# A change to a kernel

A Trainium2 kernel in raw Bass. Each change is traced through the code before it is run; then its result is given, and at the end why.

## The inputs

From the reference program:

~~~python
D_MODEL = 1024
BATCH = 1
SEQ = 512
DEPTH = 2
GRID_W = 64
CTX_LEN = 256
HEAD_DIM = 64
NA_HEADS = 4
NA_ROWS = 8
NA_COLS = 16
MLA_HEADS = 4
MLA_Q_LORA = 256
MLA_KV_LORA = 192
MLA_NOPE = 64
MLA_ROPE = 32
MLA_V = 64
SG_GROUPS = 4
SG_CHUNK = 128
SG_WIDTH = 256
GQA_HEADS = 4
GQA_KV_HEADS = 2
N_BRANCH = 4
BRANCH_WIDTH = 256
FFN_DIM = 2816
CONV_WIDTH = 3
Q_BLOCK = 128
ROPE_THETA = 10000.0
EPS = 1e-6
NEG_INF = -1e30
NA_IN = 3 * NA_HEADS * HEAD_DIM
MLA_IN = MLA_Q_LORA + MLA_KV_LORA + MLA_ROPE
SG_IN = 2 * SG_WIDTH
GQA_IN = (GQA_HEADS + 2 * GQA_KV_HEADS) * HEAD_DIM
IN_WIDTH = NA_IN + MLA_IN + SG_IN + GQA_IN
kernel_name = "hybrid_natten_mla_gmlp_gqa_diffusion_block"
~~~

The reference program's inputs, by name, type and shape:

~~~text
x: float32 [1, 512, 1024]
c: float32 [1, 1024]
ctx: float32 [1, 256, 1024]
c_ctx: float32 [1024]
w_ada: float32 [2, 1024, 6144]
b_ada: float32 [2, 6144]
w_in: float32 [2, 1024, 2272]
na_q_norm: float32 [2, 64]
na_k_norm: float32 [2, 64]
na_rpb: float32 [2, 4, 15, 31]
mla_cq_norm: float32 [2, 256]
mla_ckv_norm: float32 [2, 192]
mla_w_uq: float32 [2, 256, 384]
mla_w_ukv: float32 [2, 192, 512]
mla_q_norm: float32 [2, 96]
mla_k_norm: float32 [2, 96]
sg_v_norm: float32 [2, 256]
sg_w_s: float32 [2, 4, 128, 128]
sg_b_s: float32 [2, 4, 128]
gqa_q_norm: float32 [2, 64]
gqa_k_norm: float32 [2, 64]
w_branch: float32 [2, 4, 256, 1024]
w_gate: float32 [2, 4, 1024, 1024]
b_gate: float32 [2, 4, 1024]
w_out: float32 [2, 1024, 1024]
w_up: float32 [2, 1024, 5632]
conv_w: float32 [2, 3, 5632]
conv_b: float32 [2, 5632]
w_down: float32 [2, 2816, 1024]
~~~

## The kernel

This version passes the check below. Parts that the changes do not touch are left out, as marked.

~~~python
from contextlib import ExitStack
import concourse.bass as bass
from concourse import mybir
F32 = mybir.dt.float32
F32R = mybir.dt.float32r
ALU = mybir.AluOpType
ACT = mybir.ActivationFunctionType
AX = mybir.AxisListType
P = 128
D = 1024
KT = D // P
SEQ, CTX = 512, 256
T = SEQ + CTX
DEPTH = 2
# ... lines 15 to 18 left out
GROUPS = (8, 8, 6)
# ... lines 20 to 82 left out
                return k0 + c, n - c
            c -= n
def units(l):
    out = []
    for kind in ("mla", "gs", "na"):
        for p, heads in enumerate(((0, 3), (1, 2)) if kind == "gs" else ((0, 1), (2, 3))):
            for j in range(SEQ // P):
                if kind == "na":
                    k0, n, tc = NA_WIN[j]
                    out.append(Unit(kind, p, heads, j * P, [(SEQ, CTX), (k0, n)], tc))
                else:
                    out.append(Unit(kind, p, heads, j * P, [(0, T)], None))
            if width(l) == T:
                for j in range(CTX // P):
                    out.append(Unit(kind, p, heads, SEQ + j * P, [(SEQ, CTX)], None))
    return out
def units_until(kind, l):
    return max(u for u, x in enumerate(units(l)) if x.kind == kind) + 1
def stores_before(us, u):
    return sum(x.stores for x in us[:u])
def groups_before(us, u):
    return sum(len(x.groups) for x in us[:u])
def on_dve(x, g):
    return x.kind != "na" and g == 1
def copies_before(us, u, dve):
    return sum(on_dve(x, g) == dve for x in us[:u] for g in range(len(x.groups)))
def bank_turns(us):
    turns = []
    for u, x in enumerate(us):
        turns += [("tr", u, g) for g in range(len(x.groups))]
        if u:
            turns.append(("out", u - 1, 0))
    return turns + [("out", len(us) - 1, 0)]
class Tile:
    def __init__(self, name, visit, w, last=True, rows=P):
        self.name, self.visit, self.w, self.last, self.rows = name, visit, w, last, rows
def in_tiles(l):
    w = width(l)
    return [Tile("ckv0", 0, T), Tile("ckv1", 1, T, rows=96), Tile("gk", 2, T), Tile("cq0", 3, w), Tile("cq1", 4, w),
            Tile("gq0", 5, w), Tile("gq1", 6, w), Tile("uk0", 7, T, last=False), Tile("uk1", 7, T), Tile("nk0", 8, T),
            Tile("nk1", 9, T), Tile("uq0", 12, w, last=False), Tile("uq1", 12, w), Tile("nq0", 13, w),
            Tile("nq1", 14, w), Tile("uq2", 15, w, last=False), Tile("uq3", 15, w)]
def turn(t):
    return t if t <= 10 else t + 2
NV_TURNS = (11, 12)
class Item:
    def __init__(self, to, src, rows, w, gain, idx=0, rope=None, z=None):
        self.to, self.src, self.rows, self.w, self.gain, self.idx, self.rope = to, src, rows, w, gain, idx, rope
        self.z = len(src) if z is None else z
def items(l):
    w = width(l)
    at = {x.name: t for t, x in enumerate(in_tiles(l))}
    def mk(h):
        return Item("mk", [(at["uk%d" % h], 0, P, M_64)], (0, P), T, C_MK2, 2 * h, z=2)
    def mq(h):
        return Item("mq", [(at["uq%d" % h], 0, P, M_MLA)], (0, P), w, C_MQ, h, rope=2)
    def gq(t):
        return Item("gq", [(at["gq%d" % t], 0, P, M_64)], (0, P), w, C_GQ, t, rope=0)
    def nq(t):
        return Item("nq", [(at["nq%d" % t], 0, P, M_64)], (0, P), w, C_NAQ, t, z=len(segs(w)))
    def nk(t):
        return Item("nk", [(at["nk%d" % t], 0, P, M_64)], (0, P), T, C_NAK, t, z=2)
    return [Item("ckv", [(at["ckv0"], 0, P, M_192), (at["ckv1"], 0, HD, M_192)], (0, P), T, C_CKV),
            Item("kr", [(at["ckv1"], 64, 96, M_MLA)], (64, 96), T, C_MK, rope=2),
            Item("gk", [(at["gk"], 0, P, M_64)], (0, P), T, C_GK, 0, rope=0),
            Item("cq", [(at["cq0"], 0, P, M_256), (at["cq1"], 0, P, M_256)], (0, P), w, C_CQ),
            gq(0), gq(1), mk(0), mk(1), nk(0), nk(1), mq(0), mq(1), nq(0), nq(1), mq(2), mq(3)]
def events():
    g, s = (lambda t: ("gemm", t)), (lambda i: ("stat", i))
    return [g(0), g(1), s(0), g(2), s(1), g(3), s(2), g(4), s(3), g(5), s(4), g(6), g(7), g(8), s(5), s(6), g(9),
# ... lines 153 to 159 stand in the diff
    return max(i for i, x in enumerate(its) if any(src[0] == t for src in x.src))
def in_counts(l):
    its = items(l)
    n_rope = sum(i.rope is not None for i in its)
    return dict(sq=len(in_tiles(l)), sq_pair=sum(len(i.src) == 2 for i in its),
                sq_lo=sum(two_passes(l, i) for i in its), ss=len(its), y0=len(its), y_sq=len(its), newton=2 * len(its),
                in_raw=len(in_tiles(l)), in_zn=sum(i.z for i in its), in_hi=4, in_lo=4, rope_shuf=n_rope,
                rope_step=3 * n_rope, kr_copy=3, sub_gemm=3, nv_copy=4, nv_tr=2, nv_store=2, tok_copy=3, sg_u=2, sg_act=1,
                sg_sq=width(l) // P, sg_y0=1, sg_step=4, sg_vn=width(l) // P, sg_mix=2, sg_add=2, sg_o=2, sg_hi=2,
                sg_lo=2)
def att_counts(l):
    us = units(l)
    n, g, tables = len(us), groups_before(us, len(us)), sum(x.table is not None for x in us)
    return dict(scores=n, s_max=n, s_exp=2 * n, s_rinv=n, s_tr=g, s_pt=copies_before(us, n, False),
                s_pu=copies_before(us, n, True), s_pv=n, s_out=n, s_mul=n, s_hi=stores_before(us, n),
                s_lo=stores_before(us, n), s_tab=2 * tables, s_top=tables)
def norm_counts():
    return dict(sq=KT + 2, sq_sum=KT - 1, out_half=2, ss=2, y0=2, y_sq=2, newton=4, norm_u=2 * KT, norm_hi=2 * KT,
                norm_lo=2 * KT)
def first_norm_counts():
    return dict(sq=KT, y0=1, y_sq=1, newton=2, norm_u=2 * KT, norm_hi=2 * KT, norm_lo=2 * KT)
FIRST_LOADS = (("scale", 0), ("scale", 1), ("x", 0), ("scale", 2), ("x", 1), ("scale", 3), ("x", 2), ("scale", 4),
               ("x", 3), ("scale", 5), ("scale", 6), ("scale", 7), ("shift", 0), ("w", 0), ("shift", 1), ("w", 1),
               ("shift", 2), ("shift", 3), ("shift", 4), ("shift", 5), ("shift", 6), ("shift", 7))
SHIFT_BATCHES = ((0, 2), (2, 4), (4, 8))
def shift_batch(j):
    return next(b for b, (j0, j1) in enumerate(SHIFT_BATCHES) if j < j1)
E7_BEHIND = {T: 4, SEQ: 2}
SPLIT_BEHIND = {T: 1, SEQ: 0}
MERGE_COUNTS = dict(sub_gemm=3 * KT, br_copy=NBR * KT, gate_sig=NBR * KT, gate_mul=NBR * KT,
                    gate_add=(NBR - 1) * KT, y_hi=KT, y_lo=KT)
def up_counts(w, n):
    return dict(up_lin=2 * n, up_tap=(2 * len(segs(w)) - 1) * 2 * n, up_conv=2 * n, up_act=n, up_mul=n, up_hi=n,
                up_lo=n)
def hybrid_backbone_kernel(nc, x_in, cc_in, cb_in, w_ada, w_mod, w_all, par, sg_gain, sg_ws, sg_bs, bias_na, mask_na,
                           adab_in, mats_in, rope_in, out):
    x_spill = nc.dram_tensor("x_spill", (P, KT * T), F32, kind="Internal").ap()
    es = ExitStack()
    with es:
        def sb(name, shape, dt=F32):
            return es.enter_context(nc.sbuf_tensor(name, shape, dt))
        def sem(name):
            return es.enter_context(nc.semaphore(name))
        XY = sb("XY", [P, KT * T])
        H_hi, H_lo = sb("H_hi", [P, KT, T], F32R), sb("H_lo", [P, KT, T], F32R)
        f_at = -(-nc.sbuf_base // 32) * 32
        F_hi, F_lo = sb("F_hi", [P, KT, T], F32R), sb("F_lo", [P, KT, T], F32R)
        FA = nc.alloc_sbuf_tensor_at("FA", [P, 2 * KT, T], F32, offset=f_at)
        W_st = sb("W_st", [P, 2, BW])
        W_hi, W_lo = sb("W_hi", [P, 2, BW], F32R), sb("W_lo", [P, 2, BW], F32R)
        RA = sb("RA", [P, 7680])
        tm_at = -(-nc.sbuf_base // 32) * 32
        TM = sb("TM", [P, 5, T])
        TMR = nc.alloc_sbuf_tensor_at("TMR", [P, 2, T], F32R, offset=tm_at)
        PAR, MOD = sb("PAR", [P, N_PAR]), sb("MOD", [P, 2, ADA_T + ADA_1])
        CC, ADAB = sb("CC", [P, KT, 2]), sb("ADAB", [P, DEPTH * ADA_T])
        SGX = sb("SGX", [P, 1024])
        MT = sb("MT", [P, 6, P])
        MTR = sb("MTR", [P, len(ROUNDED), P], F32R)
        ROPE = sb("ROPE", [P, 4, SEQ])
        SM = sb("SM", [P, 64])
        PS = es.enter_context(nc.psum_tensor("PS", [P, 4096], F32))
        X3 = XY[:, :].rearrange("p (k t) -> p k t", k=KT)
        TAB = XY[:, 0:NHEAD * NAW].rearrange("p (h n) -> p h n", h=NHEAD)
        SGG, MASK = SGX[:, 0:256], SGX[:, 0:NAW]
        SGW = SGX[:, 256:768].rearrange("p (h n) -> p h n", h=NHEAD)
        SGB = SGX[:, 768:1024].rearrange("p (h n) -> p h n", h=2)
        TMA = TM[:, :, :].rearrange("p a t -> p (a t)")
        PB = [[XY[:, 3840 + T * i:3840 + T * (i + 1)] for i in range(2)], [XY[:, 5376:5376 + T], TM[:, 4, :]]]
        PT = [TMA[:, 2 * T * i:2 * T * (i + 1)] for i in range(2)]
# ... lines 230 to 238 left out
        RAW = [TM[:, 2, :], TM[:, 3, :], XY[:, 2 * T:3 * T], XY[:, 3 * T:4 * T]]
# ... lines 240 to 311 left out
        S = {n: sem(n) for n in SIGNALS}
        w_loaded = [sem("w_loaded0"), sem("w_loaded1")]
# ... lines 314 to 338 left out
        def _(sp):
# ... lines 340 to 347 left out
            for what, j in FIRST_LOADS:
                if what == "scale":
                    sp.dma_start(SCALE_W[j], w_mod[SC1 + j]).then_inc(scale_loaded[j], 16)
                elif what == "shift":
                    sp.dma_start(SHIFT_W[j], w_ada[j]).then_inc(shift_loaded[j], 16)
                elif what == "x":
# ... lines 354 to 357 left out
            for l in range(DEPTH):
                b0 = B_LAYER * l
                for v, stored in enumerate(IN_BLOCKS):
                    if b0 + v >= 2:
                        load(b0 + v, (b0 + v) % 2, B_LAYER_STORED * l + stored)
                for v, stored in enumerate(MERGE_HEAD):
# ... lines 364 to 370 left out
            last = KT * (DEPTH * len(GROUPS) - 1) + 2 * (DEPTH - 1)
            for m in range(KT):
                sp.wait_ge(S["down_add"], last + m + 1)
# ... lines 374 to 452 left out
        def _(pe):
# ... lines 454 to 461 left out
            def gemm(pi, w, slot, terms):
                n = len(terms)
                for s0, sn in segs(w)[::-1] if pi % 2 else segs(w):
                    for k, (c, r, m, hi, lo) in enumerate(terms):
                        for q, (x, y) in enumerate(((W_hi, hi), (W_hi, lo), (W_lo, hi))):
# ... lines 467 to 469 left out
            def gemm_k(pi, w, slot, k, n, hi, lo):
                for s0, sn in segs(w):
                    for q, (x, y) in enumerate(((W_hi, hi), (W_hi, lo), (W_lo, hi))):
# ... lines 473 to 475 left out
            def two_early_tiles(w, b, p):
                n_hi, n_lo = base["norm_hi"] - 2 * KT, base["norm_lo"] - 2 * KT
                for h, (s0, sn) in enumerate(halves(w)):
                    lag = KT if h == 0 else 3
                    for step in range(KT + lag):
                        for t, k in ((0, step), (1, step - lag)):
# ... lines 482 to 488 left out
                            for q, (x, y) in enumerate(((W_hi, H_hi), (W_hi, H_lo), (W_lo, H_hi))):
# ... lines 490 to 497 left out
            def f_terms(cols, first, rows=(P, P), m=P):
                return [(c, rows[k % 2], m, F_hi[:, first + k, :], F_lo[:, first + k, :]) for k, c in enumerate(cols)]
# ... lines 500 to 557 left out
            def statistic(l, its, i):
                it = its[i]
                tile, _, _, mat = it.src[0]
                if len(it.src) == 2:
                    pe.wait_ge(S["sq_pair"], base["sq_pair"] + sum(len(x.src) == 2 for x in its[:i]) + 1)
# ... lines 563 to 570 left out
                for s0, sn in segs(it.w):
                    if two_passes(l, it):
                        m = MTR[0:r, ROUNDED.index(mat), :]
# ... lines 574 to 578 left out
            def in_stage(l, ph):
                tiles, its, b0 = in_tiles(l), items(l), done[0]
# ... lines 581 to 588 left out
                def part(pi, w, slot, terms, k0, k1):
                    for k in range(k0, k1):
                        c, r, m, hi, lo = terms[k]
                        for s0, sn in segs(w):
                            for q, (x, y) in enumerate(((W_hi, hi), (W_hi, lo), (W_lo, hi))):
# ... lines 594 to 599 left out
                def free_pair(p):
# ... lines 601 to 603 left out
                    t = next(t for t in range(len(tiles)) if turn(t) == p - 3)
                    pe.wait_ge(S["in_raw"], base["in_raw"] + t + 1)
                def value_tiles(due):
                    for p in NV_TURNS:
                        free_pair(p)
                    for g in range(2):
                        b = b0 + V_NV + g
                        have_block(b)
                        for m in range(2):
                            for kk in range(4):
                                k = 4 * g + kk
                                c = 256 * kk + P * m
                                for s0, sn in segs(T):
                                    for q, (x, y) in enumerate(((W_hi, H_hi), (W_hi, H_lo), (W_lo, H_hi))):
# ... lines 618 to 622 left out
                def with_statistics(p, x, terms, due):
                    k = 0
                    for n, i in enumerate(due):
                        stop = ((3 if len(due) == 2 else 7) if two_passes(l, its[i]) else
                                (2 if len(due) == 2 else 4 if len(its[i].src) == 2 else 3)) if n == 0 else 7
                        part(p % 3, x.w, (b0 + x.visit) % 2, terms, k, stop)
                        k = stop
                        statistic(l, its, i)
                    part(p % 3, x.w, (b0 + x.visit) % 2, terms, k, len(terms)).then_inc(
                        S["block_done" if x.last else "sub_gemm"], 1)
                due = []
                for what, t in events()[2:]:
                    if what == "stat":
                        due.append(t)
                        continue
                    if what == "values":
                        value_tiles(due)
                    elif what == "gates":
# ... lines 641 to 643 left out
                    else:
                        x = tiles[t]
                        have_block(b0 + x.visit)
# ... lines 647 to 653 left out
                def su_tile(pi, visit):
                    have_block(b0 + visit)
                    gemm(pi, width(l), (b0 + visit) % 2, H_TERMS).then_inc(S["block_done"], 1)
                def nv_transposes(at, tbs):
                    for n, (tb, m) in enumerate((tb, m) for tb in tbs for m in range(2)):
# ... lines 659 to 713 left out
            def attention(l):
# ... lines 715 to 738 left out
                def my_bank(*turn):
                    t = turns.index(turn)
                    if t >= 2:
                        what, u, g = turns[t - 2]
                        if what == "out":
# ... lines 744 to 759 left out
                def values(u):
# ... lines 761 to 765 left out
                    for t in range(nk):
                        kt = us[u].column(P * t)[0] // P
                        for i, h in enumerate(us[u].heads):
# ... lines 769 to 772 left out
                    for i, h in enumerate(us[u].heads):
# ... lines 774 to 795 left out
            def merge(l, ph):
                w, b0 = width(l), done[0]
                def branches(i, u, b):
                    have_block(i * 10 + b)
                    for r in range(NBR):
                        wait(pe, "br_copy", i * 8 + (base["br_copy"] + NBR * u + r - 1))
                        gemm(2 + r % 2, w, b % 2, f_terms([256 * r, 256 * r + P], 2 * r)).then_inc(
                            S["sub_gemm" if r < NBR - 1 else "block_done"], 1)
                def gate(i, u, r, b):
                    have_block(i * 10 + b)
                    wait(pe, "gate_sig", i * 8 + (base["gate_sig"] + NBR * u + r - 1))
                    gemm(r % 2, w, b % 2, H_TERMS).then_inc(S["block_done"], 1)
# ... lines 808 to 824 left out
            def out_tiles(w, k_tiles, free, made, pair_read, tail=False):
# ... lines 826 to 838 left out
                def body(i, _):
                    for u in range(2):
# ... lines 841 to 844 left out
                        gemm(u, w, (b0 + u) % 2, f_terms([P * k for k in range(k_tiles)], 0)).then_inc(
# ... lines 846 to 851 left out
                for h, (s0, sn) in enumerate(halves(w)):
                    for t in (KT - 2, KT - 1):
# ... lines 854 to 856 left out
                        for k in range(k_tiles):
                            for q, (x, y) in enumerate(((W_hi, F_hi), (W_hi, F_lo), (W_lo, F_hi))):
# ... lines 859 to 866 left out
            def ffn(l):
                w = width(l)
                for g, n in enumerate(GROUPS):
# ... lines 870 to 872 left out
                    def body(i, _):
                        for u in range(4):
# ... lines 875 to 880 left out
                            gemm((u + 2) % 4, w, (b0 + u) % 2, H_TERMS).then_inc(S["block_done"], 1)
# ... lines 882 to 904 left out
        def _(act):
# ... lines 906 to 912 left out
            def used(i, per, b, stop=False):
                act.wait_ge(S["block_done"], i * per + (b + 1))
                if not stop:
                    split_hi(None, b % 2, i * (8 * per) + 16 * ((b + 2) // 2 + 1))
# ... lines 917 to 932 left out
                act.wait_ge(S["norm_u"], base["norm_u"] + KT * h + k + 1)
                op(H_hi[:, k, s0:s0 + sn], NU[k % 3][:, s0:s0 + sn], ACT.Identity,
                   bias=MOD[:, stream(s0), sh + k:sh + k + 1]).then_inc(S["norm_hi"], 1)
            def load_root_table():
                op(SM[:, 57:58], EPSB, ACT.Abs_reciprocal_sqrt)
            def first_norm():
                for k in range(KT):
                    square_of_x(k)
                act.wait_ge(S["eps_set"], 1)
                load_root_table()
                act.wait_ge(S["const_loaded"], 16)
                for m in range(len(ROUNDED)):
                    op(MTR[:, m, :], MT[:, ROUNDED[m], :], ACT.Copy).then_inc(S["mats_r"], 1)
                act.wait_ge(S["sq_pass"], KT)
                op(NY0, pair(3, T), ACT.Abs_reciprocal_sqrt, bias=EPSB).then_inc(S["y0"], 1)
                act.wait_ge(S["y0"], 1)
                op(NRT, NY0, ACT.Square).then_inc(S["y_sq"], 1)
                split_hi(0, 0, 16)
                for j in range(2):
                    shift_row(j)
                split_hi(1, 1, 16)
                for j in range(2, 4):
                    shift_row(j)
                for k in range(KT):
                    for h, (s0, sn) in enumerate(halves(T)):
                        act.wait_ge(S["norm_u"], 2 * k + h + 1)
                        act.wait_ge(S["sh_add"], 2 * shift_batch(k) + 2)
                        op(H_hi[:, k, s0:s0 + sn], NU[k % 3][:, s0:s0 + sn], ACT.Identity,
                           bias=MOD[:, stream(s0), SH1 + k:SH1 + k + 1]).then_inc(S["norm_hi"], 1)
                    if k in (1, 2):
                        for j in range(2 * k + 2, 2 * k + 4):
                            shift_row(j)
                base.advance(**first_norm_counts())
            def in_stage(l, ph):
                begin(act, ph, "pe", "dve")
                wait(act, "x_spilled", 16 * l)
                tiles, its, b0, w = in_tiles(l), items(l), done[0], width(l)
                subs = n_hi = 0
                def square(t):
                    if t >= 2:
                        act.wait_ge(S["ss"], base["ss"] + last_item(its, t - 2) + 1)
                    r, n = tiles[t].rows, tiles[t].w
                    if any(two_passes(l, it) and it.src[0][0] == t for it in its):
                        op(SQ_HI[t % 2][0:r, 0:n], RAW[t % 4][0:r, 0:n], ACT.Square)
                    op(SQ[t % 2][0:r, 0:n], RAW[t % 4][0:r, 0:n], ACT.Square).then_inc(S["sq"], 1)
                split = [src[0] for it in its if it.to in ("cq", "ckv") for src in it.src]
                def compressed_hi(i):
                    nonlocal n_hi
                    for q, (tile, s0, s1, _) in enumerate(its[i].src):
                        n_hi += 1
                        act.wait_ge(S["in_zn"], base["in_zn"] + z_after(its, i - 1) + q + 1)
                        op(F_hi[s0:s1, 1 + n_hi, 0:its[i].w], RAW[tile % 4][s0:s1, 0:its[i].w], ACT.Copy
                           ).then_inc(S["in_hi"], 1)
                later = behind_root = None
                for what, t in events():
                    if what == "values":
                        used(0, 0, b0 + V_NV)
                        act.wait_ge(S["block_done"], b0 + V_NV + 2)
                        for m in range(2):
                            v = pair(NV_TURNS[m] % 3)
                            op(colmajor(NVF[m][:, 0:SEQ]), rowmajor(v[:, 0:SEQ]), ACT.Copy).then_inc(S["nv_copy"], 1)
                            op(NVF[m][:, SEQ:T], v[:, SEQ:T], ACT.Copy).then_inc(S["nv_copy"], 1)
                            if m == 0:
                                used(0, 0, b0 + V_NV + 1)
                        continue
                    if what == "gates":
                        act.wait_ge(S["block_done"], b0 + V_SU0 + 1)
                        act.wait_ge(S["in_zn"], base["in_zn"] + z_after(its, 13))
                        op(SU[:, 0, 0:w], pair(1, w), ACT.Copy).then_inc(S["sg_u"], 1)
                        used(0, 0, b0 + V_SU0)
# ... lines 1003 to 1009 stand in the diff
                            act.wait_ge(S["block_done"], b0 + x.visit + 1)
                        else:
                            subs += 1
                            act.wait_ge(S["sub_gemm"], base["sub_gemm"] + subs)
                        if t >= 4:
                            act.wait_ge(S["in_zn"], base["in_zn"] + z_after(its, last_item(its, t - 4)))
                        if t - 4 in split:
                            act.wait_ge(S["in_lo"], base["in_lo"] + split.index(t - 4) + 1)
                        op(RAW[t % 4][0:x.rows, 0:x.w], pair(turn(t) % 3)[0:x.rows, 0:x.w], ACT.Copy
                           ).then_inc(S["in_raw"], 1)
                        act.wait_ge(S["in_raw"], base["in_raw"] + t + 1)
                        if x.name == "uq3" and l:
                            behind_root = t
                        elif x.name in ("gq1", "nq1") and not split_first:
                            used(0, 0, b0 + x.visit)
                            square(t)
                        else:
                            square(t)
                            if x.last and not split_first:
                                used(0, 0, b0 + x.visit)
                        if later is not None:
                            compressed_hi(later)
                            later = None
                        if x.name == "gq1":
                            act.wait_ge(S["rope_step"], base["rope_step"] + 3)
                            for h in range(1, NHEAD):
                                op(MK[h][64:96, :], MK[0][64:96, :], ACT.Copy).then_inc(S["kr_copy"], 1)
                        continue
                    it = its[t]
                    r0, r1 = it.rows
                    act.wait_ge(S["ss"], base["ss"] + t + 1)
                    y, r = Y0[t % 2][r0:r1, 0:it.w], RT[r0:r1, 0:it.w]
                    wait(act, "newton", base["newton"] + 2 * (t - 1) if t >= 2 else 0)
                    op(y, pair(3)[r0:r1, 0:it.w], ACT.Abs_reciprocal_sqrt, bias=EPSB[r0:r1, :]
                       ).then_inc(S["y0"], 1)
                    act.wait_ge(S["y0"], base["y0"] + t + 1)
                    if t:
                        act.wait_ge(S["in_zn"], base["in_zn"] + z_after(its, t - 1))
                    op(r, y, ACT.Square).then_inc(S["y_sq"], 1)
                    if it.to == "cq" and l:
                        later = t
                    elif it.to in ("cq", "ckv"):
                        compressed_hi(t)
                    if behind_root is not None:
                        square(behind_root)
                        used(0, 0, b0 + tiles[behind_root].visit)
                        behind_root = None
                def store_nv(n, tbs):
                    act.wait_ge(S["nv_tr"], base["nv_tr"] + n + 1)
                    op(NV[:, tbs[0]:tbs[1], :].rearrange("p a b -> p (a b)"),
                       PS[:, 3072:3072 + 256 * (tbs[1] - tbs[0])], ACT.Copy).then_inc(S["nv_store"], 1)
                used(0, 0, b0 + V_TOK)
                store_nv(0, (0, 4))
                used(0, 0, b0 + V_TOK + 1)
                used(0, 0, b0 + V_TOK + 2)
                store_nv(1, (4, 6))
                act.wait_ge(S["block_done"], b0 + V_TOK + 4)
                op(GV[:, :, :], BANKS[:, :, 0:P], ACT.Copy).then_inc(S["tok_copy"], 1)
                act.wait_ge(S["in_zn"], base["in_zn"] + z_after(its, 99))
                op(SV[:, 0:w // P, :], BANKS[:, 0:w // P, P:P + 256], ACT.Gelu_apprx_tanh).then_inc(S["tok_copy"], 1)
                op(SU[:, 0, 0:w], SU[:, 0, 0:w], ACT.Gelu_apprx_tanh).then_inc(S["sg_act"], 1)
                used(0, 0, b0 + V_TOK + 3)
                n_ch = w // P
                act.wait_ge(S["tok_copy"], base["tok_copy"] + 2)
                for n in range(n_ch):
                    op(TM[:, n // 3, 256 * (n % 3):256 * (n % 3) + 256], SV[:, n, :], ACT.Square,
                       accum_out=SM[:, n:n + 1]).then_inc(S["sg_sq"], 1)
                act.wait_ge(S["sg_sq"], base["sg_sq"] + n_ch)
                op(SM[:, 8:8 + n_ch], SM[:, 0:n_ch], ACT.Abs_reciprocal_sqrt, scale=1.0 / 256, bias=EPSB
                   ).then_inc(S["sg_y0"], 1)
                act.wait_ge(S["block_done"], b0 + V_SU1 + 1)
                op(SU[:, 1, 0:w], pair(3, w), ACT.Gelu_apprx_tanh).then_inc(S["sg_u"], 1)
                act.wait_ge(S["block_done"], b0 + V_MV + 1)
                op(MV[:, :, :].rearrange("p a b -> p (a b)"), PS[:, 1536:3072], ACT.Copy).then_inc(S["tok_copy"], 1)
                done[0] = b0 + B_IN
            def attention(l):
                us, turns, w = units(l), bank_turns(units(l)), width(l)
                def exp(u, i):
                    n, e = us[u].n, 2 * (u % 2) + i
                    act.wait_ge(S["s_max"], base["s_max"] + u + 1)
                    if u >= 2:
                        act.wait_ge(S["s_tr"], base["s_tr"] + groups_before(us, u - 1))
                    op(PB[u % 2][i][:, 0:n], score_set(u, n)[:, i, :], ACT.Exp, bias=SM[:, 32 + e:33 + e],
                       accum_out=SM[:, 40 + e:41 + e]).then_inc(S["s_exp"], 1)
                def store_hi(u):
                    act.wait_ge(S["s_mul"], base["s_mul"] + u + 1)
                    for o, x in f_pairs(F_hi, us[u], OUT[:, 0:P]):
                        op(o, x, ACT.Copy).then_inc(S["s_hi"], 1)
                def copy_pt(u, g):
                    first, stop = us[u].groups[g]
                    act.wait_ge(S["s_tr"], base["s_tr"] + groups_before(us, u) + g + 1)
                    wait(act, "s_pv", base["s_pv"] + u - 1 if u >= 2 else 0)
                    op(PT[u % 2][:, P * first:P * stop], bank(6 + turns.index(("tr", u, g)) % 2)[:, 0:P * (stop - first)],
                       ACT.Copy).then_inc(S["s_pt"], 1)
                exp(0, 0)
                exp(0, 1)
                for u in range(len(us)):
                    if len(us[u].groups) == 1 and u + 1 < len(us):
                        exp(u + 1, 0)
                        exp(u + 1, 1)
                        store_hi(u - 2)
                        copy_pt(u, 0)
                        continue
                    copy_pt(u, 0)
                    later = us[u].kind != "na"
                    if u >= 2 and not later:
                        store_hi(u - 2)
                    if u + 1 < len(us):
                        exp(u + 1, 0)
                    if u >= 2 and later:
                        store_hi(u - 2)
                    if len(us[u].groups) > 1 and not on_dve(us[u], 1):
                        copy_pt(u, 1)
                    if u + 1 < len(us):
                        exp(u + 1, 1)
                    for g in range(2, len(us[u].groups)):
                        copy_pt(u, g)
                    if u == 0:
                        for g in range(2):
                            act.wait_ge(S["sg_o"], base["sg_o"] + g + 1)
                            op(F_hi[:, 4 + g, 0:w], SU[:, g, 0:w], ACT.Copy).then_inc(S["sg_hi"], 1)
                        used(0, 0, done[0] - 2)
                        used(0, 0, done[0] - 1)
# ... lines 1133 to 1136 left out
            def merge(l, ph):
# ... lines 1138 to 1146 left out
                def copies(i, u, b):
                    for r in range(NBR):
                        if r < NBR - 1:
                            act.wait_ge(S["sub_gemm"], i * 6 + (base["sub_gemm"] + 3 * u + r + 1))
                        else:
                            used(i, 10, b)
# ... lines 1153 to 1155 left out
                def sigmoid(i, u, r, b, split_behind=False):
                    if split_behind:
                        act.wait_ge(S["block_done"], b + 10 * i + 1)
                    else:
                        used(i, 10, b)
# ... lines 1161 to 1164 left out
                def body(i, last):
                    for u in range(2):
# ... lines 1167 to 1177 left out
                        for r in range(NBR):
                            final = last and u == 1 and r == NBR - 1
                            sigmoid(i, u, r, b + r + 1, final)
                            if last and u == 1:
                                for k in range(2 * r, min(2 * r + 2, KT - 1)):
                                    split_y(k)
                            if final:
                                used(i, 10, b + r + 1)
# ... lines 1186 to 1189 left out
            def out_tiles(w, name, last_phase=False, tail=None, reloads=0):
                b0 = done[0]
                def body(i, final):
                    for u in range(2):
                        early = tail is not None
                        if early:
                            used(i, 2, b0 + u)
# ... lines 1197 to 1200 left out
                        if not early:
                            used(i, 2, b0 + u, stop=final)
# ... lines 1203 to 1217 left out
                for k in range(KT):
                    high(w, 0, k, tail)
                    if k == SPLIT_BEHIND[w]:
                        used(0, 2, b0 + KT - 2)
# ... lines 1222 to 1225 left out
                    if k == E7_BEHIND[w] + 2:
                        used(0, 2, b0 + KT - 1)
# ... lines 1228 to 1233 left out
            def ffn(l, ph):
                w = width(l)
                for g, n in enumerate(GROUPS):
                    begin(act, ph + 2 * g, "pe", "dve")
                    b0, t0 = done[0], sum(GROUPS[:g])
                    def body(i, _):
                        for u in range(4):
                            used(i, 4, b0 + u)
# ... lines 1242 to 1258 left out
                    last = g == len(GROUPS) - 1
                    out_tiles(w, "down_add", l == DEPTH - 1 and last,
                              SH1 + ADA_T * (l + 1) if l < DEPTH - 1 and last else None)
# ... lines 1262 to 1285 left out
        def _(dve):
# ... lines 1287 to 1297 left out
            def used(i, per, b, stop=False):
                dve.wait_ge(S["block_done"], i * per + (b + 1))
                if not stop:
                    split_lo(b % 2, i * per + (b + 3))
# ... lines 1302 to 1373 left out
            def first_norm():
                for j in range(5):
                    scale_sums(j)
                dve.wait_ge(S["const_loaded"], 16)
                nc.vector.tensor_reduce(SH_SUM, MT[:, M_ID, :].rearrange("p (g m) -> p m g", g=4)[:, 0:2, :], AX.X,
                                        ALU.add).then_inc(S["sh_sum"], 1)
                scale_sums(5)
                scale_sums(6)
                m = pair(3, T)
                dve.wait_ge(S["sq_pass"], KT)
                dve.wait_ge(S["y_sq"], 1)
                stt(NRT, m, EPS, NRT, ALU.add, ALU.mult).then_inc(S["newton"], 1)
                dve.wait_ge(S["newton"], 1)
                stt(NRT, NRT, -3.0, NY0, ALU.add, ALU.mult).then_inc(S["newton"], 1)
                dve.wait_ge(S["newton"], 2)
                scale_sums(7)
                scales(0, KT)
                def product(k):
                    wait(dve, "norm_lo", 2 * (k - 2))
                    for s0, sn in halves(T):
                        stt(NU[k % 3][:, s0:s0 + sn], X3[:, k, s0:s0 + sn],
                            MOD[:, stream(s0), SC1 + k:SC1 + k + 1], NRT[:, s0:s0 + sn], ALU.mult, ALU.mult
                            ).then_inc(S["norm_u"], 1)
                def low(k):
                    for h, (s0, sn) in enumerate(halves(T)):
                        dve.wait_ge(S["norm_hi"], 2 * k + h + 1)
                        stt(H_lo[:, k, s0:s0 + sn], NU[k % 3][:, s0:s0 + sn],
                            MOD[:, stream(s0), SH1 + k:SH1 + k + 1], H_hi[:, k, s0:s0 + sn].bitcast(F32),
                            ALU.add, ALU.subtract).then_inc(S["norm_lo"], 1)
                product(0)
                shifts(0)
                dve.wait_ge(w_loaded[0], 16)
                split_lo(0, 1)
                low(0)
                product(1)
                dve.wait_ge(w_loaded[1], 16)
                split_lo(1, 2)
                low(1)
                product(2)
                shifts(1)
                for k in range(3, KT):
                    product(k)
                    if k == 4:
                        shifts(2)
                    low(k - 1)
                low(KT - 1)
                base.advance(**first_norm_counts())
            def in_stage(l, ph):
                begin(dve, ph, "pe", "act")
                tiles, its, b0, w = in_tiles(l), items(l), done[0], width(l)
                z = n_lo = n_rope = 0
                def compressed_lo(i):
                    nonlocal n_lo
                    for tile, s0, s1, _ in its[i].src:
                        n_lo += 1
                        dve.wait_ge(S["in_hi"], base["in_hi"] + n_lo)
                        sub(F_lo[s0:s1, 1 + n_lo, 0:its[i].w], RAW[tile % 4][s0:s1, 0:its[i].w],
                            F_hi[s0:s1, 1 + n_lo, 0:its[i].w]).then_inc(S["in_lo"], 1)
                def square_low(t):
                    for it in its:
                        if two_passes(l, it) and it.src[0][0] == t:
                            dve.wait_ge(S["sq"], base["sq"] + t + 1)
                            if it.to == "kr":
                                dve.wait_ge(S["sq_pair"], base["sq_pair"] + 1)
                            r, n = tiles[t].rows, it.w
                            sub(SQ_LO[t % 2][0:r, 0:n], SQ[t % 2][0:r, 0:n], SQ_HI[t % 2][0:r, 0:n]
                                ).then_inc(S["sq_lo"], 1)
                def pair_of_squares(t):
                    for it in its:
                        if len(it.src) == 2 and it.src[1][0] == t:
                            dve.wait_ge(S["sq"], base["sq"] + t + 1)
                            r, n = it.src[1][2], it.w
# ... lines 1446 to 1457 stand in the diff
                        continue
                    if what == "gates":
                        used(0, 0, b0 + V_SU0)
# ... lines 1461 to 1467 stand in the diff
                            compressed_lo(later)
                            later = None
                        continue
                    it = its[t]
                    r0, r1 = it.rows
                    newton(r0, r1, it.w, t, base["ss"] + t + 1, Y0[t % 2], RT)
                    for q, (tile, s0, s1, _) in enumerate(it.src):
                        src, d = RAW[tile % 4], dest(it) if it.to not in ("mk", "cq", "ckv") else None
                        gain = PAR[s0:s1, it.gain + q:it.gain + q + 1]
                        if it.to in ("cq", "ckv"):
                            stt(src[s0:s1, 0:it.w], src[s0:s1, 0:it.w], gain, RT[s0:s1, 0:it.w], ALU.mult, ALU.mult
                                ).then_inc(S["in_zn"], 1)
                            z += 1
                        elif it.to in ("nq", "nk"):
                            stt(colmajor(d[:, 0:SEQ]), rowmajor(src[r0:r1, 0:SEQ]), gain, rowmajor(RT[r0:r1, 0:SEQ]),
                                ALU.mult, ALU.mult).then_inc(S["in_zn"], 1)
                            if it.w == T:
                                stt(d[:, SEQ:T], src[r0:r1, SEQ:T], gain, RT[r0:r1, SEQ:T], ALU.mult, ALU.mult
                                    ).then_inc(S["in_zn"], 1)
                            z += it.z
                        elif it.to == "mk":
                            for h in range(2):
                                e0, e1 = HD * h, HD * (h + 1)
                                stt(MK[it.idx + h][0:HD, :], src[e0:e1, 0:T], PAR[e0:e1, it.gain:it.gain + 1],
                                    RT[e0:e1, 0:T], ALU.mult, ALU.mult).then_inc(S["in_zn"], 1)
                            z += it.z
                        else:
                            stt(d[:, 0:it.w], src[r0:r1, 0:it.w], gain, RT[r0:r1, 0:it.w], ALU.mult, ALU.mult
                                ).then_inc(S["in_zn"], 1)
                            z += 1
                    if it.to == "cq" and l:
                        later = t
                    elif it.to in ("cq", "ckv"):
                        compressed_lo(t)
                    if it.rope is not None:
                        dve.wait_ge(S["in_zn"], base["in_zn"] + z)
                        dl, s = rope_operands(it)
                        wait(dve, "rope_step", base["rope_step"] + 3 * n_rope)
                        nc.vector.stream_shuffle(s, dl, ROT_MLA if it.rope else ROT_GQA).then_inc(S["rope_shuf"], 1)
                        n_rope += 1
                for v in range(V_TOK, V_TOK + 4):
                    used(0, 0, b0 + v)
                n_ch = w // P
                c = [base["sg_step"]]
                ms, y, t = SM[:, 0:n_ch], SM[:, 8:8 + n_ch], SM[:, 16:16 + n_ch]
                def step(ins):
                    ins.then_inc(S["sg_step"], 1)
                    c[0] += 1
                    dve.wait_ge(S["sg_step"], c[0])
                dve.wait_ge(S["sg_loaded"], 48 * (l + 1))
                dve.wait_ge(S["sg_y0"], base["sg_y0"] + 1)
                step(nc.vector.tensor_scalar(ms, ms, 1.0 / 256, EPS, ALU.mult, ALU.add))
                step(tt(t, ms, y, ALU.mult))
                step(stt(t, t, -0.5, y, ALU.mult, ALU.mult))
                step(stt(t, t, 1.5, y, ALU.add, ALU.mult))
                for n in range(n_ch):
                    stt(SV[:, n, :], SV[:, n, :], SM[:, 16 + n:17 + n], SGG, ALU.mult, ALU.mult
                        ).then_inc(S["sg_vn"], 1)
                for g in range(2):
                    dve.wait_ge(S["sg_mix"], base["sg_mix"] + g + 1)
                    o, u = SGO[:, 0:w], SU[:, g, 0:w]
                    if g == 0:
                        dve.wait_ge(S["sg_act"], base["sg_act"] + 1)
                    else:
                        dve.wait_ge(S["sg_u"], base["sg_u"] + 2)
                    wait(dve, "sg_o", base["sg_o"] + g)
                    tt(o.rearrange("p (n q) -> p n q", q=P), pair(3 * g, w).rearrange("p (n q) -> p n q", q=P),
                       SGB[:, g:g + 1, :].to_broadcast([P, n_ch, P]), ALU.add).then_inc(S["sg_add"], 1)
                    dve.wait_ge(S["sg_add"], base["sg_add"] + g + 1)
                    tt(u, o, u, ALU.mult).then_inc(S["sg_o"], 1)
                done[0] = b0 + B_IN
            def attention(l):
                us, turns, w, n_tab = units(l), bank_turns(units(l)), width(l), [0]
                def maximum(u):
# ... lines 1542 to 1552 left out
                    for i, h in enumerate(x.heads):
# ... lines 1554 to 1558 left out
                def copy_pt(u, g):
# ... lines 1560 to 1562 left out
                    nc.vector.tensor_copy(PT[u % 2][:, P * first:P * stop],
                                          bank(6 + turns.index(("tr", u, g)) % 2)[:, 0:P * (stop - first)]
# ... lines 1565 to 1570 left out
                def scaled(u):
                    b = bank(6 + turns.index(("out", u, 0)) % 2)
# ... lines 1573 to 1584 left out
                for u in range(len(us)):
# ... lines 1586 to 1597 left out
                    if u == 0:
# ... lines 1599 to 1601 left out
                        used(0, 0, done[0] - 2)
                        used(0, 0, done[0] - 1)
# ... lines 1604 to 1608 left out
            def merge(l, ph):
# ... lines 1610 to 1632 left out
                def body(i, last):
                    for u in range(2):
# ... lines 1635 to 1637 left out
                        for v in range(3 if head else 1):
                            used(i, 10, b + v)
                        for s in range(NBR, per // 2):
                            mod_tile(i, u * (per // 2) + s - NBR)
                        for r in range(NBR):
                            final = last and u == 1 and r == NBR - 1
                            if (not head or r > 1) and not final:
                                used(i, 10, b + r + 1)
# ... lines 1646 to 1654 left out
                            if final:
                                split_y(KT - 2)
                                used(i, 10, b + r + 1)
                                split_y(KT - 1)
                            mod_tile(i, (u + 1) * (per // 2) - NBR + r)
                            if last and u == 1 and not final:
# ... lines 1661 to 1670 left out
            def out_tiles(w, gate, name, last_phase=False, tail=None, reloads=0):
                b0 = done[0]
                def body(i, final):
                    for u in range(2):
                        early = tail is not None
                        dve.wait_ge(S["block_done"], i * 2 + (b0 + u + 1))
                        if early:
                            used(i, 2, b0 + u)
# ... lines 1679 to 1682 left out
                        for c, (s0, sn) in enumerate(segs(w)):
# ... lines 1684 to 1698 left out
                        if not early:
                            used(i, 2, b0 + u, stop=final and last_phase)
# ... lines 1701 to 1726 left out
                for k in range(KT):
# ... lines 1728 to 1732 left out
                    if k == SPLIT_BEHIND[w]:
                        used(0, 2, b0 + KT - 2)
# ... lines 1735 to 1738 left out
                used(0, 2, b0 + KT - 1)
# ... lines 1740 to 1748 left out
            def ffn(l, ph):
                w = width(l)
                taps = 2 * len(segs(w)) - 1
                for g, n in enumerate(GROUPS):
                    begin(dve, ph + 2 * g, "pe", "act")
                    b0, t0 = done[0], sum(GROUPS[:g])
                    def body(i, _):
                        for u in range(4):
                            used(i, 4, b0 + u)
# ... lines 1758 to 1787 left out
                    last = g == len(GROUPS) - 1
                    out_tiles(w, G2, "down_add", l == DEPTH - 1 and last,
                              (SC1 + ADA_T * (l + 1), SH1 + ADA_T * (l + 1)) if l < DEPTH - 1 and last else None)
# ... lines 1791 to 1810 left out
def kernel(**inputs):
# ... lines 1812 to 1842 left out
    for l in range(DEPTH):
# ... lines 1844 to 1882 left out
        for i, c in enumerate((C_W0, C_W1, C_W2)):
# ... lines 1884 to 1899 left out
    for e, (first, dim, rows) in enumerate(((0, HD, P), (64, 32, 96))):
# ... lines 1901 to 1920 left out
~~~

## The check

Each version is built for the chip and then run in the instruction-level simulator with its race detector on. The run must end, and the outputs must be finite and agree with the reference within bounds. A version can fail by a data race, a semaphore race, a deadlock, NaN or inf, wrong values, a read of memory that it has not written, or a refusal by the build. The simulator fills memory that was never written with NaN and refuses most reads of bytes that still belong to an earlier tile.

## Change 1, to the kernel above

~~~diff
--- before.py
+++ after.py
@@ -153,7 +153,7 @@
             s(7), g(10), s(8), s(9), ("values", 0), g(11), g(12), s(10), s(11), g(13), s(12), g(14), g(15), g(16),
             s(13), s(14), ("gates", 0), s(15)]
 def two_passes(l, it):
-    return l == 0 and len(it.src) == 1
+    return len(it.src) == 1
 def z_after(its, i):
     return sum(x.z for x in its[:i + 1])
 def last_item(its, t):
@@ -1003,7 +1003,7 @@
                         continue
                     if what == "gemm":
                         x = tiles[t]
-                        split_first = x.last and (t == 0 or l == 0 and True)
+                        split_first = x.last and (t == 0 or True)
                         if split_first:
                             used(0, 0, b0 + x.visit)
                         elif x.last:
@@ -1446,12 +1446,13 @@
                             s = SQ[(t - 1) % 2][0:r, 0:n]
                             tt(s, s, SQ[t % 2][0:r, 0:n], ALU.add).then_inc(S["sq_pair"], 1)
                 order, later = events(), None
+                nq1 = next(t for t, x in enumerate(tiles) if x.name == "nq1") if l else None
                 if l:
-                    nq1 = order.index(("gemm", next(t for t, x in enumerate(tiles) if x.name == "nq1")))
-                    order[nq1 - 1], order[nq1] = order[nq1], order[nq1 - 1]
                     uq3 = order.index(("gemm", len(tiles) - 1))
                     order[uq3], order[uq3 + 1] = order[uq3 + 1], order[uq3]
-                for what, t in order:
+                for e, (what, t) in enumerate(order):
+                    if l and order[e + 1:e + 2] == [("gemm", nq1)]:
+                        used(0, 0, b0 + tiles[nq1].visit)
                     if what == "values":
                         used(0, 0, b0 + V_NV)
                         used(0, 0, b0 + V_NV + 1)
@@ -1461,7 +1462,7 @@
                         continue
                     if what == "gemm":
                         pair_of_squares(t)
-                        if tiles[t].last:
+                        if tiles[t].last and t != nq1:
                             used(0, 0, b0 + tiles[t].visit)
                         square_low(t)
                         if later is not None:
~~~

### Trace

1. Hunks in order.
   - `two_passes` drops `l == 0`. In layer 1 the single-source items now use `SQ_HI`, `SQ_LO`, semaphore `sq_lo` and the rounded matrices `MTR`.
   - ACT `split_first` becomes `x.last` for both layers. This moves `used`, and so `split_hi` of slot `b % 2`, before the raw copy.
   - DVE drops the swap of the nq1 gemm event. Instead it calls `used(nq1.visit)` before the event preceding that gemm. The uq3 swap stays.
   - DVE skips `used` at nq1's own gemm event.

2. Is `sq_lo` counted consistently in layer 1? `in_counts` sums `two_passes(l, it)`, so it follows the new definition. The two-pass items sit on tiles 1, 2, 5, 6, 7, 8, 9, 10, 11, 12, 13, 14, 15, 16. These rise in the same order as items 1, 2, 4 to 15. DVE calls `square_low(t)` at gemm events in rising t, so increments come in item order. That is 14 in each layer, and the base advance agrees with it.

3. Are SQ_HI and SQ_LO reused safely in layer 1? `square(t)` waits `ss >= base + last_item(its, t - 2) + 1` before it rewrites slot `t % 2`. `square_low(t)` waits `sq >= base + t + 1`, and that ACT square sits behind the same `ss` wait. So the old SQ_LO has been read before the slot is rewritten. Where SQ_HI and SQ_LO lie is in left-out lines. PE's waits inside `statistic` are left out as well.

4. DVE around nq1. The events are `... s(11), g(13), s(12), g(14), g(15), g(16), s(13), s(14), gates, s(15)`, and nq1 is tile 14 with visit 14. At l=1, e at `s(12)` sees `("gemm", 14)` next, so `used(0, 0, b0 + 14)` comes first and waits `block_done >= b0 + 15`. Can this block for ever? PE issues statistic 12 inside gemm 14. It needs the low square of tile 13, which DVE made at `g(13)`. PE's `free_pair(16)` needs `in_raw` of the tile with turn 13, tile 11. Neither needs DVE's `s(12)`.

5. That DVE `split_lo` also waits for ACT's high split of the same block. ACT does `s(12)` first: `ss`, then newton at `base + 22` (items up to 10), then `in_zn` through item 11. DVE has issued the newton and `in_zn` increments before its new `used`. ACT then reaches `g(14)`, where `split_first` is true, and splits. No cycle appears. At l=0, `nq1` is None, `t != nq1` is always true, and the inserted call is guarded by `l`.

6. PE needs `sq_lo` of tile 14 for statistic 13. DVE at `g(14)` runs `square_low(14)`, before the swapped `s(13)`. For tile 16, DVE order is `g(15), s(13), g(16), s(14)`. `square_low(16)` waits `sq` of tile 16, which ACT gives after root 13. DVE's `s(13)` itself needs only root 13, so this closes too.

7. Now the ACT gemm event per tile in layer 1. For gq1 and nq1, `elif x.name in ("gq1", "nq1") and not split_first` is now false. The else branch squares, and `if x.last and not split_first` adds no split, so each splits once. For ordinary last tiles the leading `used` is the only one. Tiles with `last=False` (7, 11, 15) have `split_first` false and never split.

8. The remaining tile is uq3, t = 16, visit 15, `last` true. At l=1:
   - `if split_first: used(0, 0, b0 + x.visit)` runs, which is split number one.
   - `if x.name == "uq3" and l: behind_root = t` still holds.
   - After root 13, `if behind_root is not None:` runs `square(behind_root)` and then `used(0, 0, b0 + tiles[behind_root].visit)`, unconditionally. This is split number two of the same block.
   Before the change `split_first` was false at l=1 for t = 16, so only the second call existed. At l=0 `behind_root` stays None.

9. What does the second call do? `used` is `act.wait_ge(S["block_done"], b + 1)` and then `split_hi(None, b % 2, 16 * ((b + 2) // 2 + 1))`. Both thresholds are those the first call already met, so neither wait holds it back. It again reads `W_st[:, b % 2]` and writes `W_hi[:, b % 2]`. The body of `split_hi` is left out. Its operands follow from the staging scheme and from the paired `split_lo(b % 2, i * per + (b + 3))`, whose threshold is one high split per block: block b+2 needs b+3.

10. Who else uses those bytes? With b = b0+15, the first split prepares block b+2. DVE's matching `split_lo` follows at its `g(16)`, after `s(13)`. Once both splits of block b+2 are counted, SP may load block b+4 into the same `W_st` slot. DVE leaves `s(13)` once `y_sq` of item 13 is up. ACT after that same `y_sq` still has `square(16)` and the duplicate split to do. `split_lo` waits only for the high-split count, which the first call supplied. So does anything order the duplicate's read of `W_st` before SP's DMA write? SP's exact waits are left out, but thresholds of one split per block are met by the first call. Nothing printed orders the duplicate ahead of that write.

11. The duplicate also writes `W_hi` of slot `(b0+15) % 2` while DVE's `split_lo` reads it to form `W_lo`. DVE's wait was met by the first call, so that write is unordered against the read. The surplus increment persists as well. Every later `split_lo(slot, n)` sees a count one too high, so DVE may subtract from a `W_hi` not yet rewritten. PE's block waits may be loosened likewise. Engines synchronise only through semaphores, as the Trainium skill's architecture overview states, so an early count leaves real unordered accesses.

12. Could it hang instead? An extra increment only eases `wait_ge`, and the duplicate's waits are already satisfied. All high-split increments come from one ACT queue, so no second engine competes for the count. Wrong values could follow, but the overlap comes first.

13. Weighing. The `two_passes` extension and the DVE reordering trace through without a cycle. The fault is the doubled high split behind uq3 in layer 1. It leaves ACT's second write of the `W_hi` slot unordered with DVE's read, leaves its read of `W_st` unordered with the next load, and shifts the split count by one for the rest of the kernel. The forecast is a report of a data race on the weight buffers.

Verdict before the run: it fails with a data race (chance of passing: 4 in 100).

### Result

The version failed with a data race.

~~~text
RaceCondition: Single-core race (core 0)
READ(W_hi) without proper synchronization with prior op WRITE(W_hi) which is Activation instruction #801, but this READ is only synchronized with Activation instructions through #798.
Prior Instruction I-12972 : ACT Activation wait:S[w_loaded0]>=1264 out=[dt.float32r@W_hi_set:[[2048, 128], [1, 1024]]] in=[dt.float32@W_st_set:[[2048, 128], [1, 1024]], 0, 1, 0] func=ActivationFunctionType.Copy  update:S[w_hi]++1
Current Instruction I-17483 : DVE TensorTensor wait:S[w_hi]>=157 out=[dt.float32r@W_lo_set:[[2048, 128], [1, 1024]]] in=[dt.float32@W_st_set:[[2048, 128], [1, 1024]], dt.float32@W_hi_set:[[2048, 128], [1, 1024]]] op=AluOpType.subtract  update:S[w_lo]++1
~~~

## Trying a fix

Steps 8 to 11 found this. Activation #801 is the second split; #798 is root 13's `y_sq`, with `square(16)` between. `w_loaded0` at 1264 and `w_hi` at 157 both give b = 154, block 156. One call must go; deleting the later keeps split-first.

~~~diff
--- before.py
+++ after.py
@@ -1053,5 +1053,4 @@
                     if behind_root is not None:
                         square(behind_root)
-                        used(0, 0, b0 + tiles[behind_root].visit)
                         behind_root = None
                 def store_nv(n, tbs):
~~~

With the later call gone, every last tile of layer 1 is split once, before its raw copy, and `w_hi` again rises once per block. DVE's `split_lo` at `g(16)` then waits for the only write. The remaining call needs uq3's finished gemm, which the raw copy needs too, so no cycle appears. Left-out placements of `SQ_HI`, `SQ_LO` and PE's waits in `statistic` could still hide a second fault in layer 1. Chance of passing: 88 in 100.

The patched version passed the check.

The pass shows that one high split of uq3's slot is enough and that the check finds no second fault in the layer 1 squares; the patched version was not run on a chip. The patch cures the fault. It gives up placing uq3's split behind root 13 in layer 1. Keeping `split_first` false there would also mend it. That DVE is synchronized through #798, the `y_sq` square, rests on left-out waits in DVE's `newton`.

## Why change 1 failed

The rule comes from the code and the message: a wait for a count covers the producer's work only up to the increment that reaches the count. The first split already supplies the count that DVE's `split_lo` waits for, so that wait does not order a further write behind it against DVE's read, and the message shows that no other wait does. Before the change `split_first` was false for uq3 in layer 1, which left one call.

The architecture page says engines synchronise only through semaphores, so a chip is exposed too (not run). The duplicate rewrites equal values as long as `W_st` still holds the same block, but the surplus count may let a later `split_lo` read a `W_hi` slot that ACT has not yet rewritten for its block.

The trace in hindsight. The forecast was right: steps 8 and 11 decide the case and hold. The result supports step 9's inference about the left-out `split_hi`: it holds a Copy from `W_st` to `W_hi` with a `w_hi` increment. Step 10, on the next load into `W_st`, rested on left-out SP waits and is not confirmed by the message. The patched version has neither the duplicate's `W_st` read nor the surplus count. Its pass also supports the closings of steps 2 to 6 in the simulator.

To carry over. When a condition that chooses between an early and a deferred call is widened, follow every deferred path, such as `behind_root`, and count that each block still gets exactly one split and one `w_hi` increment.
